# A change to a kernel

A Trainium2 kernel in raw Bass. Each change is traced through the code before it is run; then its result is given, and at the end why.

## The inputs

From the reference program:

~~~python
D_MODEL = 1024
BATCH = 1
SEQ = 512
DEPTH = 2
GRID_W = 64
CTX_LEN = 256
HEAD_DIM = 64
MIX_HALF = D_MODEL // 2
N_MOD = 9
D_FF = ((8 * D_MODEL // 3 + 127) // 128) * 128
EPS = 1e-6
ROPE_THETA = 10000.0
NEG = -1e30
N_EVEN = (DEPTH + 1) // 2
N_ODD = DEPTH // 2
A_HEADS = MIX_HALF // HEAD_DIM
A_KV_HEADS = A_HEADS // 4
WINDOW = 128
A_BLOCK = 128
A_W = A_HEADS * HEAD_DIM
A_KV = A_KV_HEADS * HEAD_DIM
B_GROUPS = MIX_HALF // HEAD_DIM
B_CHUNK = 128
B_W = B_GROUPS * HEAD_DIM
EVEN_SPLIT = [A_W, A_W + A_KV, A_W + 2 * A_KV, A_W + 2 * A_KV + B_W]
EVEN_IN = A_W + 2 * A_KV + 2 * B_W
EVEN_MIX = A_W + B_W
POOL_WINDOWS = (2, 4, 8, 16)
C_GROUPS = len(POOL_WINDOWS)
C_W = MIX_HALF
C_GROUP_W = C_W // C_GROUPS
D_HEADS = MIX_HALF // HEAD_DIM
D_W = D_HEADS * HEAD_DIM
NA_ROWS = 8
NA_COLS = 16
ODD_SPLIT = [C_W, C_W + D_W, C_W + 2 * D_W]
ODD_IN = C_W + 3 * D_W
ODD_MIX = C_W + D_W
DEPTH_2 = 1
HEAD_DIM_2 = 128
DN_HEADS = D_MODEL // 256
CONV_WIDTH = 4
CHUNK = 64
def setup_inputs(seed=0):
    out = dict(first_inputs(seed))
    for name, value in second_inputs(seed + 1).items():
        if name != "x":
            out[name + "_2"] = value
    return out
def setup_inputs(seed=0):
    import zlib
    import numpy as np
    out = dict(_drawn_inputs(seed))
    spreads = {}
    factors = {'ctx': 2.836,
     'a_q_gain': 8.0,
     'a_k_gain': 8.0,
     'a_sink': 8.0,
     'b_v_gain': 7.67,
     'b_bias': 3.44,
     'c_scale': 2.851,
     'd_q_gain': 8.0,
     'd_k_gain': 8.0,
     'd_rpb': 8.0,
     'norm_w_2': 5.685,
     'dn_dt_bias_2': 8.0,
     'dn_norm_w_2': 8.0,
     'q_norm_w_2': 8.0,
     'k_norm_w_2': 8.0}
    for name, (base, spread) in spreads.items():
        noise = np.random.default_rng([zlib.crc32(name.encode()), seed]).standard_normal(out[name].shape)
        drawn = base * np.exp(spread * noise) if base else spread * noise
        out[name] = jnp.asarray(drawn.astype(out[name].dtype))
    for name, factor in factors.items():
        out[name] = (out[name] * factor).astype(out[name].dtype)
    return out
~~~

## The kernel

This version passes the check below. Parts that the changes do not touch are left out, as marked.

~~~python
import concourse.bass as bass
from concourse import mybir
import numpy as np
from contextlib import ExitStack
P = 128
D = 1024
KD = D // P
TX, TC = 512, 256
T = TX + TC
TZ = T + 2
ZROW = T + 64
SHIFT = T
# ... lines 13 to 42 left out
class Tile:
    def __init__(self, n, stage, k):
        self.n, self.stage, self.k = n, stage, k
        self.words = {"ada": 2 * 512, "mod": D}.get(stage.name, stage.chunks * P)
# ... lines 47 to 86 left out
def build(nc, t):
# ... lines 88 to 95 left out
    with ctx:
# ... lines 97 to 101 left out
        def sb(name, at, shape, dt=f32):
# ... lines 103 to 112 left out
        R_AT = region(R_SIZE)
        SCR_AT = region(words(4, T))
# ... lines 115 to 122 left out
        scr = sb("scr", SCR_AT, [4, T])
        ident = small("ident", [P])
        ones = small("ones", [P])
# ... lines 126 to 132 left out
        eps_c = small("eps_c", [4])
# ... lines 134 to 138 left out
        ncol = small("ncol", [T // P])
        ssx = small("ssx", [T // P])
# ... lines 141 to 146 left out
        psum = ctx.enter_context(nc.psum_tensor("psum", [P, 4096], f32))
# ... lines 148 to 153 left out
        cb = sb("cb", R_AT + words(18, T), [2, D])
        xin = sb("xin", ZH_AT, [6, D])
        adaw = sb("adaw", R_AT, [12, 1024])
        xsq = sb("xsq", SCR_AT, [2, D])
        rf = sb("rf", R_AT + words(23, T), [T])
# ... lines 159 to 232 left out
        outb = sb("outb", R_AT + words(10240), [4, D])
        made = {}
        def S(name):
            if name not in made:
                made[name] = ctx.enter_context(nc.semaphore(name))
            return made[name]
        raw_loaded = [S(f"raw_loaded{c}") for c in range(NRAW)]
        w_hi, w_lo, tile_done, drained = S("w_hi"), S("w_lo"), S("tile_done"), S("drained")
        silu_done, gate_scaled = S("silu_done"), S("gate_scaled")
# ... lines 242 to 276 left out
        def zcol(a):
            at = TC + a * P if a < TX // P else a * P - TX
            return slice(at, at + P)
# ... lines 280 to 303 left out
        def split_hi(act, n):
# ... lines 305 to 309 left out
            nc.scalar.activation(wh[:, wslot(n), 0:w], raw[:, n % NRAW, 0:w], ACT.Copy).then_inc(w_hi, 1)
# ... lines 311 to 320 left out
        def chunk_products(stage, n, q, xh, xl):
            at = TILES[n].slot * stage.pitch
            for j, (w, x) in enumerate(((wh, xh), (wh, xl), (wl, xh))):
                for s, e, to in stage.segs:
                    last = nc.tensor.matmul(
                        psum[:, at + to:at + to + e - s],
# ... lines 327 to 373 left out
        def drain_to(dve, stage, dst, lead=0, norm=None, then=None):
            def use(n, k):
                if norm is not None and k == 0:
                    norm_factors(dve, norm)
                dve.wait_ge(tile_done, done(n))
                for g, s, e, a in stage.parts:
                    to = TC if g == 0 else 0
                    ins = nc.vector.tensor_tensor(dst[:, k, lead + s:lead + e], acc(n, a, a + e - s),
                                                  rf[:, to:to + e - s], ALU.mult)
                if stage.biased:
                    link(dve, "dve", ins)
                    for g, s, e, a in stage.parts:
                        ins = nc.vector.tensor_scalar(dst[:, k, lead + s:lead + e], dst[:, k, lead + s:lead + e],
                                                      acc(n, SHIFT + g, SHIFT + g + 1), None, ALU.add)
                ins.then_inc(drained, 1)
                if then:
                    then(n, k)
            dve_tiles(dve, stage, use)
        def residual(dve, stage, gate, n, k):
            dve.wait_ge(tile_done, done(n))
            for g, s, e, a in stage.parts:
                x, col = acc(n, a, a + e - s), gate(k, g)
                if col is None:
                    last = nc.vector.tensor_tensor(h[:, k, s:e], x, h[:, k, s:e], ALU.add)
                else:
                    last = nc.vector.scalar_tensor_tensor(h[:, k, s:e], x, col, h[:, k, s:e],
                                                          ALU.mult, ALU.add)
            last.then_inc(drained, 1)
        def drain_residual(dve, stage, gate, norm=None, split=None):
            def use(n, k):
                residual(dve, stage, gate, n, k)
                if k >= 1:
                    if split:
                        operand_lo(dve, norm, k - 1, split)
                    if norm is not None:
                        add_squares(dve, norm, k - 1, stage.tokens)
            dve_tiles(dve, stage, use)
            if split:
                operand_lo(dve, norm, KD - 1, split)
            if norm is not None:
# ... lines 414 to 422 stand in the diff
        def norm_scale(k):
            if k == 6:
                return lambda c, g: cols[:, NW2 + c:NW2 + c + 1]
            layer, kind = NORM_SHIFT[k]
            return lambda c, g: amul[:, layer, kind // 3, c, g:g + 1]
        def norm_parts(k):
            return PARTS_OF["full"] if NORM_TOKENS[k] == T else PARTS_OF["x+"]
        def square(act, k, c, tokens):
            if c >= 2:
                act.wait_ge(n_add, KD * (k - 1) + c - 1)
            nc.scalar.activation(scr[:, c % 2, 0:tokens], h[:, c, 0:tokens], ACT.Square).then_inc(n_sq, 1)
        def add_squares(dve, k, c, tokens):
            dve.wait_ge(n_sq, KD * (k - 1) + c + 1)
            s = scr[:, SQ_ALL, 0:tokens]
            if c == 0:
                nc.vector.tensor_copy(s, scr[:, 0, 0:tokens]).then_inc(n_add, 1)
            else:
                dve.wait_ge(n_add, KD * (k - 1) + c)
                nc.vector.tensor_tensor(s, s, scr[:, c % 2, 0:tokens], ALU.add).then_inc(n_add, 1)
        def shift_cols(k, c):
            layer, kind = NORM_SHIFT[k]
            return (slice(c, c + 4), mod[:, layer, kind, c:c + 4, :])
        def shifts_before(k, c):
            return 2 * k + c // 4 + 1
        def operand_hi(act, k, c):
            if c % 4 == 0 and k in NORM_SHIFT:
                act.wait_ge(mod_done, MOD_OF_NORM[k] + (2 if k == 0 and c else 0))
                to, m = shift_cols(k, c)
                nc.scalar.activation(zh[:, to, SHIFT:TZ], m, ACT.Copy).then_inc(shift_hi, 1)
            for g, s, e, a in norm_parts(k):
                last = nc.scalar.activation(zh[:, c, a:a + e - s], h[:, c, s:e], ACT.Copy, scale=norm_scale(k)(c, g))
            last.then_inc(n_hi, 1)
        def operand_lo(dve, k, c, scale):
            if c % 4 == 0 and k in NORM_SHIFT:
                dve.wait_ge(shift_hi, shifts_before(k, c))
                to, m = shift_cols(k, c)
                nc.vector.tensor_tensor(zl[:, to, SHIFT:TZ], m, zh[:, to, SHIFT:TZ], ALU.subtract)
            dve.wait_ge(n_hi, KD * k + c + 1)
            for g, s, e, a in norm_parts(k):
                last = nc.vector.scalar_tensor_tensor(zl[:, c, a:a + e - s], h[:, c, s:e], scale(c, g),
                                                      zh[:, c, a:a + e - s], ALU.mult, ALU.subtract)
            last.then_inc(n_z, 1)
        def next_operand(act, k, stage):
            def use(n, c):
                act.wait_ge(drained, DR[n])
                operand_hi(act, k, c)
                square(act, k, c, stage.tokens)
            return use
        def squares_of(act, k, stage):
            def use(n, c):
                act.wait_ge(drained, DR[n])
# ... lines 474 to 506 stand in the diff
                        side=lambda q: beside(pe, k, q))
        def beside(pe, k, q):
            if k == 0 and q == 0:
# ... lines 510 to 515 stand in the diff
                last = nc.tensor.matmul(psum[:, NSUM + a:NSUM + a + 1], scr[:, SQ_ALL, a * P:(a + 1) * P],
                                        ones[:, 0:1], start=True, stop=True)
            last.then_inc(n_sum, 1)
            pe.wait_ge(n_r, k + 1)
            for a in range(tokens // P):
                last = nc.tensor.matmul(psum[:, NPS + a * P:NPS + (a + 1) * P],
# ... lines 522 to 528 stand in the diff
            for c in range(KD):
                act.wait_ge(n_t, c + 1)
                nc.scalar.activation(scr[:, c % 2, 0:tokens], scr[:, c % 2, 0:tokens], ACT.Identity,
                                     bias=bias(c, 0), scale=scale(c, 0)).then_inc(n_zf, 1)
                act.wait_ge(n_zf, c + 1)
                nc.scalar.activation(zh[:, c, TC:T], scr[:, c % 2, 0:tokens], ACT.Copy).then_inc(n_hi, 1)
        def norm_dve(dve, k, tokens):
# ... lines 536 to 542 stand in the diff
            scaled(0)
            scaled(1)
            for c in range(KD):
                dve.wait_ge(n_hi, KD * k + c + 1)
                nc.vector.tensor_tensor(zl[:, c, TC:T], scr[:, c % 2, 0:tokens],
                                        zh[:, c, TC:T], ALU.subtract).then_inc(n_z, 1)
                if c + 2 < KD:
                    dve.wait_ge(n_z, KD * k + c + 1)
                    scaled(c + 2)
        hid_hi, hid_done = S("hid_hi"), S("hid_done")
        NORM_OF_FFN = [0, 2, 3, 5]
        AFTER_FFN = [1, 3, 4, 6]
        def modcol(layer, kind):
            return lambda c, g: mod[:, layer, kind, c, g:g + 1]
        def mulcol(layer, s):
            return lambda c, g: amul[:, layer, s, c, g:g + 1]
        def ffn_parts(f):
            return [(ST[f"ffn{f}_up{i}"], ST[f"ffn{f}_down{i}"], f * NJ + at) for i, (at, _) in enumerate(PARTS)]
        def ffn_pe(pe, f):
            k = NORM_OF_FFN[f]
            if f == 3:
                norm_pe(pe, k, TX)
            for up, down, pairs in ffn_parts(f):
                if pairs > f * NJ:
                    products(pe, up, zh, zl)
                elif f < 3:
                    products(pe, up, zh, zl, **beside_first(pe, k))
                else:
                    products(pe, up, zh, zl, ready=lambda q: pe.wait_ge(n_z, KD * k + q + 1))
                products(pe, down, hidh, hidl, own_ready=lambda q: pe.wait_ge(hid_done, pairs + q + 1))
        def ffn_act(act, f):
            k, layer, s = NORM_OF_FFN[f], f // 2, 2 * (f % 2)
            if f == 3:
                norm_act(act, k, TX, mulcol(layer, s), modcol(layer, 3 * s))
            for up, down, pairs in ffn_parts(f):
                def silu(n, j):
# ... lines 579 to 582 left out
                    to = scr[:, j // 2 % 2, :]
                    if f == 3:
                        act.wait_ge(tile_done, done(n))
                        last = nc.scalar.activation(to[:, 0:TX], acc(n, 0, TX), ACT.Silu)
                    else:
                        act.wait_ge(gate_scaled, pairs + j // 2 + 1)
                        for g, _, _, a in up.parts:
                            part = to[:, a:a + (TX, TC)[g]]
                            last = nc.scalar.activation(part, part, ACT.Silu,
                                                        bias=gshift[:, j // 2 % 2, g:g + 1])
# ... lines 593 to 595 left out
        def ffn_dve(dve, f):
# ... lines 597 to 600 left out
            for up, down, pairs in ffn_parts(f):
                def hidden(n, j):
                    jj, b = j // 2, j // 2 % 2
                    p, gate = scr[:, 2 + b, 0:tok], scr[:, b, 0:tok]
                    if f < 3:
                        if pairs == f * NJ and j == 0:
                            norm_factors(dve, k)
                        dve.wait_ge(tile_done, done(n))
                        to = p if j % 2 else gate
                        ins = nc.vector.tensor_tensor(to, acc(n, 0, T), rf[:, 0:T], ALU.mult)
# ... lines 611 to 633 left out
                dve.wait_ge(mod_done, 18 * layer + 2 * (3 * s + 2) + 2)
# ... lines 635 to 637 left out
        def bc(ap, shape):
            return ap.unsqueeze(2).to_broadcast(shape)
        def mid(ap, n):
            return ap.unsqueeze(1).to_broadcast([P, n, ap.shape[-1]])
        chain = {}
        def link(eng, name, ins):
            chain[name] = chain.get(name, 0) + 1
            ins.then_inc(S(name + "_chain"), 1)
            eng.wait_ge(S(name + "_chain"), chain[name])
        consts = S("consts_loaded")
        x_in, x_sq = [S(f"x_loaded{a}") for a in range(3)], S("x_squares")
        ada_in = [S(f"ada_loaded{b}") for b in range(ADA_START // 2)]
        first_loads = [(csc, "csc"), (ident, "c_ident")]
        first_in = S("first_loaded")
        const_loads = [(ones, "c_ones"), (sel64, "c_sel64"), (sel128, "c_sel128"), (perm_a, "c_perm_a"),
                       (perm_b, "c_perm_b"), (eps_c, "c_eps"), (ngain, "ngain"),
                       (cols, "cols"), (adab, "adab")]
        ada_row, ada_tr, scc_hi, scc_lo, silu_c = [S(x) for x in
            ("ada_row", "ada_tr", "silu_c_hi", "silu_c_lo", "silu_c")]
        x_tr, x_cp = S("x_transposed"), [S("x_copied_act"), S("x_copied_dve")]
        ADA_ORDER = [(0, b) for b in (0, 2, 1, 3)] + [(0, b) for b in range(4, 18)] + [(1, b) for b in range(18)]
        cb_in, cb_silu = S("c_rows_loaded"), S("c_rows_silu")
# ... lines 660 to 669 left out
        def mod_rows(dve, n):
# ... lines 671 to 679 left out
            for g in range(both):
                last = nc.vector.scalar_tensor_tensor(w if g == both - 1 else psum[:, MOD_AT:MOD_AT + D], w, 1.0,
# ... lines 682 to 689 left out
        def mod_finish(dve, layer, kind, c, both, ins):
# ... lines 691 to 699 left out
            ins.then_inc(mod_done, 1)
        def ada_pe(pe, j):
            b = j // 4
            at = ADA_ACC + b % 2 * 512
# ... lines 704 to 719 left out
        def ada_columns(pe, b):
            pe.wait_ge(ada_row, b + 1)
            for i in range(4):
                m = MT + b % 4 * 16 + i * 4
                last = nc.tensor.transpose(psum[:, m:m + 4], adarow[0:4, b % 2, i * P:(i + 1) * P], ident[0:4, 0:4])
            last.then_inc(ada_tr, 1)
        def ada_hi(act, h):
# ... lines 727 to 730 left out
            nc.scalar.activation(wh[:, wslot(n), :], adaw[:, n % 12, :], ACT.Copy).then_inc(w_hi, 1)
# ... lines 732 to 736 left out
        def ada_sums(act, b):
# ... lines 738 to 740 left out
            at = ADA_ACC + b % 2 * 512
            nc.scalar.activation(adarow[0:4, b % 2, :], psum[0:4, at:at + 512], ACT.Copy).then_inc(ada_row, 1)
        def ada_mod(dve, b):
# ... lines 744 to 747 left out
            both = psum[:, MT + b % 4 * 16:MT + b % 4 * 16 + 16].rearrange("p (c n) -> p c n", n=4)
# ... lines 749 to 760 left out
        def start_pe(pe):
            pe.wait_ge(first_in, 16 * len(first_loads))
            for a in range(6):
# ... lines 764 to 766 left out
                for c in range(KD):
                    last = nc.tensor.transpose(psum[:, a % 2 * 1024 + c * P:a % 2 * 1024 + (c + 1) * P],
                                               xin[:, a, c * P:(c + 1) * P], ident[:])
# ... lines 770 to 781 left out
        def start_act(act):
# ... lines 783 to 785 left out
            nc.scalar.activation(scc4[:, :, 0:2], scc[:, :, 0:2], ACT.Copy).then_inc(scc_hi, 1)
            for a in (0, 2, 4):
# ... lines 788 to 790 left out
                nc.scalar.activation(xsq[:, 0, :], xin[:, a, :], ACT.Square, accum_out=ssx[:, a:a + 1]).then_inc(x_sq, 1)
                act.wait_ge(x_tr, a + 1)
                nc.scalar.activation(*x_copy(a), ACT.Copy).then_inc(x_cp[0], 1)
# ... lines 794 to 816 left out
        def start_dve(dve):
# ... lines 818 to 820 left out
            scale = norm_scale(0)
            for a in (1, 3, 5):
# ... lines 823 to 825 left out
                nc.vector.scalar_tensor_tensor(xsq[:, 1, :], xin[:, a, :], 1.0, xin[:, a, :], ALU.mult, ALU.mult,
                                               accum_out=ssx[:, a:a + 1]).then_inc(x_sq, 1)
# ... lines 828 to 836 left out
            operand_lo(dve, 0, 0, scale)
            operand_lo(dve, 0, 1, scale)
            ada_lo(dve, 6)
            operand_lo(dve, 0, 2, scale)
# ... lines 841 to 843 left out
            operand_lo(dve, 0, 3, scale)
            split_lo(dve, ADA_START + 1)
            ada_mod(dve, 3)
            for c in range(4, KD):
                operand_lo(dve, 0, c, scale)
        hn_sq, hn_mm, hn_sd, hn_r, hn_bc, hn_n, hn_rot, hn_tmp, hn_f = [S("head_" + x) for x in
# ... lines 850 to 853 left out
        class Group:
# ... lines 855 to 867 left out
            def factors(self, it, a):
                if self.heads == 2:
                    return self.sq[:, it.k % 2, a * P:(a + 1) * P]
                return self.rr[:, 0, it.at + a:it.at + a + 1].to_broadcast([P, P])
        groups, counts = {}, {"k": 0, "r": 0}
        hn_rep = S("head_repeated")
# ... lines 874 to 892 left out
        def head_spread(pe, gr, i):
# ... lines 894 to 900 left out
            for a in range(it.tokens // P):
                last = nc.tensor.matmul(spread_at(gr, it)[:, a * P:(a + 1) * P], gr.factors(it, a), ident[:],
# ... lines 903 to 931 left out
        def head_roots(act, gr):
            act.wait_ge(hn_mm, gr.items[-1].k + 1)
            nc.scalar.activation(gr.rr[:, 0, 0:gr.total], psum[:, gr.sums:gr.sums + gr.total], ACT.Sqrt,
                                 bias=eps_c[:, 0:1], scale=gr.mean).then_inc(hn_sd, 1)
        def heads_act(act, name, squared=0, fill=None):
# ... lines 937 to 943 left out
            if gr.heads == 2:
                act.wait_ge(hn_r, gr.number + 1)
                for i, it in enumerate(gr.items):
# ... lines 947 to 949 left out
                    nc.scalar.activation(gr.sq[:, it.k % 2, 0:it.tokens].rearrange("p (n d) -> p n d", n=n),
                                         gr.rr[:, 0, it.at:it.at + n].unsqueeze(2).to_broadcast([P, n, 64]),
                                         ACT.Copy).then_inc(hn_rep, 1)
        def head_reciprocals(dve, gr):
            dve.wait_ge(hn_sd, gr.number + 1)
            nc.vector.reciprocal(gr.rr[:, 0, 0:gr.total], gr.rr[:, 0, 0:gr.total]).then_inc(hn_r, 1)
# ... lines 956 to 993 left out
        scr_sq, scr_rr = scr[:, 0:2, :], scr[:, 2:4, :]
# ... lines 995 to 1006 left out
        at_qk, at_s, at_e, at_p, at_t, at_pc, at_pv, at_hi, at_o = [S("att_" + x) for x in
            ("scores", "scores_read", "exp", "probs", "transposed", "probs_t", "pv", "out_hi", "out")]
        O0 = 3072
        class Unit:
            def __init__(self, keys, segs, vals, out, scale, s, pt, c0=0, sink=None, before=None):
                self.keys, self.segs, self.vals, self.out, self.scale = keys, segs, vals, out, scale
# ... lines 1013 to 1031 left out
        def att_pe(pe, name, fill=None):
            us = units[name]
            lag = us[0].lag
            for i in range(len(us) + lag + 1):
# ... lines 1036 to 1042 left out
                if lag <= i < len(us) + lag:
# ... lines 1044 to 1047 left out
                    for j in range(len(u.vals)):
                        last = nc.tensor.transpose(psum[:, u.pt0 + j * P:u.pt0 + (j + 1) * P],
                                                   u.probs(u.c0 + j * P, P), ident[:])
# ... lines 1051 to 1062 left out
        def att_act(act, name, fill=None):
            us = units[name]
            lag = us[0].lag
            for i in range(len(us) + lag + 1):
                if lag <= i < len(us) + lag:
# ... lines 1068 to 1071 left out
                    nc.scalar.activation(u.pt[:, u.u % 2, 0:len(u.vals) * P],
                                         psum[:, u.pt0:u.pt0 + len(u.vals) * P], ACT.Copy).then_inc(at_pc, 1)
                if i < len(us):
# ... lines 1075 to 1077 left out
                    e = nc.scalar.activation(u.probs(u.c0, w), u.probs(u.c0, w),
                                             ACT.Exp, bias=nmx[:, k:k + 1], accum_out=rsum[:, k:k + 1])
                    if u.sink is not None:
                        e = nc.scalar.activation(esink[:, k:k + 1], u.sink, ACT.Exp, bias=nmx[:, k:k + 1])
                    e.then_inc(at_e, 1)
                if i > lag and len(us[i - lag - 1].out) == 3:
                    u = us[i - lag - 1]
                    act.wait_ge(at_pv, u.u + 1)
                    nc.scalar.activation(u.out[1], u.output(), ACT.Copy).then_inc(at_hi, 1)
                if fill:
                    fill(ATT_FILLS[i])
        def att_dve(dve, name, hi_before, fill=None):
            us = units[name]
            lag = us[0].lag
            def scale_scores(u):
# ... lines 1093 to 1098 left out
                for c, cw, m, *own in u.segs:
                    scale = own[0] if own else u.scale
                    if m is None:
                        ins = nc.vector.tensor_scalar(u.probs(c, cw), u.scores(c, cw), scale, None, ALU.mult)
                    else:
                        ins = nc.vector.scalar_tensor_tensor(u.probs(c, cw), u.scores(c, cw), scale, m,
# ... lines 1105 to 1113 left out
            def divide(u):
# ... lines 1115 to 1119 left out
                link(dve, "dve", nc.vector.reciprocal(rinv[:, k:k + 1], rsum[:, k:k + 1]))
# ... lines 1121 to 1138 left out
        ev_loaded, ev_mask_in = S("ev_loaded"), S("ev_mask_loaded")
        gelu_done, v_tr, v_cp = S("gelu_done"), S("v_transposed"), S("v_copied")
        vv_tr, vv_cp, mx_mm, mx_d, mx_hi, cat_lo = [S(x) for x in
# ... lines 1142 to 1151 left out
        def ev_units():
            us = []
            for hd in range(8):
# ... lines 1155 to 1161 left out
                for n in range(6):
                    s = slice(n * P, (n + 1) * P)
                    out = (r, zh[r, hd // 2, zcol(n)], zl[r, hd // 2, zcol(n)])
                    if n < 4:
# ... lines 1166 to 1173 left out
                        us.append(Unit(keys=keys, c0=c0, segs=[(c0, w, ev_mask[:, c0:c0 + w])],
                                            scale=0.125, vals=[val(x) for x in tiles], sink=sink,
                                            out=out, s=ev_s, pt=ev_pt))
                    else:
                        us.append(Unit(keys=[(q[:, s], k[:, TX:T], 0, 256)], segs=[(0, 256, None)],
                                            scale=0.125, vals=[val(4), val(5)], sink=sink, out=out,
# ... lines 1180 to 1183 left out
        def even_pe(pe):
            products(pe, EI, zh, zl, **beside_first(pe, 1))
            pe.wait_ge(drained, all_drained(EI))
            for a in range(6):
                last = nc.tensor.transpose(psum[:, 3072 + a * P:3072 + (a + 1) * P],
                                           ev[:, 6, a * P:(a + 1) * P], ident[:])
# ... lines 1190 to 1192 left out
            for a in range(6):
                if a >= 2:
                    pe.wait_ge(vv_cp, a - 1)
                for m in range(4):
                    last = nc.tensor.transpose(psum[:, a % 2 * 512 + m * P:a % 2 * 512 + (m + 1) * P],
                                               ev[:, 11 + m, a * P:(a + 1) * P], ident[:])
# ... lines 1199 to 1215 left out
            products(pe, EO, zh, zl, freed=z_free)
        def even_act(act):
# ... lines 1218 to 1227 left out
            for a in range(6):
                act.wait_ge(vv_tr, a + 1)
                nc.scalar.activation(vvt[:, a, :], psum[:, a % 2 * 512:a % 2 * 512 + 512], ACT.Copy)\
                    .then_inc(vv_cp, 1)
            for a in range(6):
                act.wait_ge(mx_d, a + 1)
                nc.scalar.activation(zh[:, 4:8, zcol(a)],
                                     scr[:, a % 2, 0:512].rearrange("p (m n) -> p m n", m=4), ACT.Copy)\
# ... lines 1236 to 1244 left out
            for c in range(KD):
                if c < KD - 1:
                    act.wait_ge(z_free, c + 1)
# ... lines 1248 to 1251 left out
        def even_dve(dve):
# ... lines 1253 to 1261 left out
            for a in range(6):
                dve.wait_ge(mx_mm, a + 1)
                b = scr[:, a % 2, 0:512].rearrange("p (m n) -> p m n", m=4)
# ... lines 1265 to 1271 left out
                nc.vector.tensor_tensor(zl[:, 4:8, zcol(a)], b, zh[:, 4:8, zcol(a)],
# ... lines 1273 to 1276 left out
            dve.wait_ge(mod_done, 12)
# ... lines 1278 to 1281 left out
                residual(dve, EO, lambda c, g: mod[:, 0, 5, c, g:g + 1], n, k)
                if k >= 2:
                    add_squares(dve, 2, k - 2, T)
            dve_tiles(dve, EO, out_tile)
            for c in (KD - 2, KD - 1):
                operand_lo(dve, 2, c, norm_scale(2))
            for c in (KD - 2, KD - 1):
                add_squares(dve, 2, c, T)
        OX, OKV, OO = ST["od_in_x"], ST["od_in_kv"], ST["od_out"]
        od_loaded = S("od_loaded")
        nb_in = [S("nb_loaded0"), S("nb_loaded1")]
        ovt_tr, ovt_cp, pool_in, pool_mm, pool_hi, pool_lo = [S(x) for x in
            ("odv_transposed", "odv_copied", "pooled", "pool_sum", "pool_hi", "pool_lo")]
        def od_units():
            us = []
            for hd in range(8):
                r = slice(hd % 2 * 64, hd % 2 * 64 + 64)
                m = hd // 2
                for n in range(4):
                    s = slice(n * P, (n + 1) * P)
                    q = ox[r, 4 + m, s]
                    off = (NA_R - 1 - 2 * n) * GW
                    before = None
                    if n == 0:
                        def before(dve, hd=hd):
                            dve.wait_ge(nb_in[hd % 2], 16 * (hd // 2 + 1))
                    us.append(Unit(keys=[(q, okv[r, m, 0:TX], 0, TX), (q, okv[r, m, TX:T], TX, TC)],
                                        segs=[(0, TX, nbias[:, hd % 2, off:off + TX]), (TX, TC, None)],
                                        scale=0.125, before=before, s=od_s, pt=od_pt,
                                        vals=[ovt[:, a, m * P:(m + 1) * P] for a in range(6)],
                                        out=(r, zh[r, 4 + m, zcol(n)], zl[r, 4 + m, zcol(n)])))
            return us
        GW, NA_R = 64, 8
# ... lines 1315 to 1321 stand in the diff
            for hd in range(8):
                if hd >= 2:
                    pool.wait_ge(at_s, NU_EVEN + 4 * (hd - 1))
                pool.dma_start(nbias[:, hd % 2, :], t["nbias"][hd]).then_inc(nb_in[hd % 2], 16)
        def odd_pe(pe):
            products(pe, OX, zh, zl, **beside_first(pe, 4))
            products(pe, OKV, zh, zl)
            pe.wait_ge(drained, all_drained(OKV))
            for a in range(6):
                if a >= 2:
                    pe.wait_ge(ovt_cp, a - 1)
                for m in range(4):
                    last = nc.tensor.transpose(psum[:, 3072 + a % 2 * 512 + m * P:3072 + a % 2 * 512 + (m + 1) * P],
                                               okv[:, 4 + m, a * P:(a + 1) * P], ident[:])
                last.then_inc(ovt_tr, 1)
            pe.wait_ge(od_loaded, 32)
            for g in range(4):
                pe.wait_ge(pool_in, g + 1)
                nc.tensor.matmul(psum[:, g * 512:g * 512 + TX], wpool[:, g, :], ox[:, g, :],
                                 start=True, stop=True).then_inc(pool_mm, 1)
            pe.wait_ge(pool_lo, 4)
            heads_pe(pe, "odd")
            after_heads(pe, "odd")
            pe.wait_ge(ovt_cp, 6)
            att_pe(pe, "odd")
            pe.wait_ge(at_o, NU_ODD)
            products(pe, OO, zh, zl)
        def odd_act(act):
            act_tiles(act, OX, lambda n, k: norm_roots(act, 4) if k == 0 else None)
            act_tiles(act, OKV)
            for g in range(4):
                act.wait_ge(pool_mm, g + 1)
                nc.scalar.activation(zh[:, g, TC:T], psum[:, g * 512:g * 512 + TX], ACT.Copy,
                                     scale=cols[:, CS + g:CS + g + 1]).then_inc(pool_hi, 1)
# ... lines 1356 to 1359 left out
        def odd_dve(dve):
# ... lines 1361 to 1396 left out
            dve.wait_ge(mod_done, 30)
# ... lines 1398 to 1401 left out
        dn_loaded, conv_d, conv_s, ba_mm, ba_w, z_silu, gates_d, dn_fin, dn_hi, dn_lo = [S(x) for x in
            ("dn_loaded", "conv_done", "conv_silu", "ba_sum", "ba_split", "z_silu", "decay_done",
             "dn_gated", "dn_hi", "dn_lo")]
        s_zero, dmask_loaded, x_out, x_back = [S(x) for x in
            ("state_zero", "dn_masks_loaded", "x_put_away", "x_taken_back")]
        g_sig, sz_silu = S("gates_sig"), S("swz_silu")
        BA0, BAR = 1024, 1536
        ba_rows, ba_cp = S("ba_rows"), S("ba_rows_copied")
# ... lines 1410 to 1447 left out
                    split_lo(dve, s.n[k] + AHEAD)
                if q == s.chunks - 1:
                    run.late.append((s, k))
        def finish(run, step):
            while run.left():
                step(4)
            step(0)
        GATES0, HEADS, STATE, OUT0, OUT1 = 10, 8, 1, 5, 5
        LV = range(1, 6)
        pe_n = ([(s, "col") for s in (0, 1)] + [(s, x) for s in (0, 1) for x in ("row", "kk", "tm")] +
                [(0, "ut"), (1, "ut")] +
                [(s, f"{x}{lv}") for lv in LV for x in ("x", "tu") for s in (0, 1)] + [(0, "uw"), (1, "uw")] +
                [(0, "ws0"), (0, "up0"), (0, "ws1"), (0, "up1"), (1, "ws0"), (0, "o"), (1, "up0"), (1, "ws1"),
                 (1, "up1"), (1, "o")])
        act_n = ([(s, "gc") for s in (0, 1)] + [(s, x) for s in (0, 1) for x in ("eg", "er", "et")] +
                 [(0, "tt"), (1, "tt")] +
                 [(s, f"x{lv}") for lv in LV for s in (0, 1)] + [(s, x) for x in ("uw", "o") for s in (0, 1)])
        dve_n = ([(0, "gb"), (1, "gb")] +
                 [(s, x) for s in (0, 1) for x in ("dl", "be", "et", "el", "lt", "vb", "u1", "c1")] +
                 [(s, x) for lv in LV for x in ([f"c{lv + 1}"] if lv < 5 else []) + [f"u{lv}+"] for s in (0, 1)] +
                 [(s, x) for s in (0, 1) for x in ("v0", "s0", "v1", "s1")])
        dve_n = [y for s, x in dve_n for y in
                 ([(s, "tt" + x[1])] if x in ("u1+", "u2+", "u3+", "u4+") else []) +
                 [(s, "tu" + x[1]) if x[-1] == "+" else (s, x)]]
        dp, da, dd = Steps(S("dn_pe"), pe_n), Steps(S("dn_act"), act_n), Steps(S("dn_dve"), dve_n)
        def bank(b, n=512):
            return psum[:, b * 512:b * 512 + n]
        def bank4(b):
            return bank(b).rearrange("p (h n) -> p h n", h=4)
        scratch = t["out"].rearrange("(p a) (b d) -> p (a b) d", p=P, b=2)
        def dn_pool(pool):
            pool.wait_ge(drained, all_drained(ST["ffn3_down2"]))
            pool.dma_start(scratch, h[:, :, 0:TX]).then_inc(x_out, 16)
# ... lines 1481 to 1487 stand in the diff
            return lambda steps, name, a: eng.wait_ge(steps.sem, steps.at(a, name))
        GCOL, ROW, BET, KK, KQ, KT, VT = 7, 2, 3, 4, 5, 6, 7
        XB, UB, TB = (2, 5), (3, 6), (4, 7)
        def dn_cols_pe(pe, pair):
            w = waiter(pe)
            for a in pair:
                if a and a % 2 == 0:
                    w(dd, "s1", a - 1)
                    w(da, "o", a - 1)
                g4 = dncol[:, GG, a * 4:a * 4 + 4]
                c = bank(GCOL, 16)[:, a % 2 * 8:a % 2 * 8 + 8]
                nc.tensor.matmul(c[:, 0:4], CUM, g4, start=True, stop=True)
                nc.tensor.matmul(c[:, 4:8], BLK, g4, start=True, stop=True).then_inc(dp.sem, 1)
        def dn_head_pe(pe, a):
            w, buf = waiter(pe), dnbs[a % 2]
            tok = slice(4 + a * P, 4 + (a + 1) * P)
            w(dd, "gb", a)
            if a % 2:
                w(dd, "lt", a - 1)
            for hd in range(4):
                nc.tensor.matmul(bank4(ROW)[:, hd], buf["xx"][:, hd], CUM, start=True, stop=True)
                last = nc.tensor.matmul(bank4(BET)[:, hd], buf["uc"][:, hd], ident[:], start=True, stop=True)
            last.then_inc(dp.sem, 1)
            for hd in range(4):
                q, k = dn[:, hd, tok], dn[:, 4 + hd, tok]
                nc.tensor.matmul(bank4(KK)[:, hd], k, k, start=True, stop=True)
                last = nc.tensor.matmul(bank4(KQ)[:, hd], k, q, start=True, stop=True)
            last.then_inc(dp.sem, 1)
            if a % 2:
                w(dd, "vb", a - 1)
            else:
                w(da, "gc", a + 1)
            for hd in range(4):
                nc.tensor.transpose(bank4(KT)[:, hd], dn[:, 4 + hd, tok], ident[:])
                last = nc.tensor.transpose(bank4(VT)[:, hd], dn[:, 8 + hd, tok], ident[:])
            last.then_inc(dp.sem, 1)
        def dn_invert_pe(pe, pair):
            w = waiter(pe)
            for a in pair:
# ... lines 1527 to 1529 left out
                for hd in range(4):
                    last = nc.tensor.transpose(bank4(ROW + a % 2)[:, hd], dnbs[a % 2]["uu"][:, hd], ident[:])
# ... lines 1532 to 1621 left out
        def dn_pair_act(act, pair, fill):
            w = waiter(act)
            def run(out, in_, f=ACT.Copy, **kw):
# ... lines 1625 to 1647 left out
            for a in pair:
                w(dp, "uw", a)
                nc.scalar.activation(dnbs[a % 2]["xx"][:], bank4(TB[a % 2]), ACT.Copy)
# ... lines 1651 to 1656 left out
        def dn_pair_dve(dve, pair, fill):
# ... lines 1658 to 1667 left out
            for a in pair:
# ... lines 1669 to 1696 left out
                done(tt(buf["uu"][:], mid(ident[:, :], 4), buf["uc"][:], ALU.subtract), "u1", a)
# ... lines 1698 to 1727 left out
        def dn_pe(pe):
# ... lines 1729 to 1747 left out
            for a in range(4):
                last = nc.tensor.transpose(psum[:, BA0 + a * NBA:BA0 + (a + 1) * NBA],
                                           drr[0:NBA, 1, a * P:(a + 1) * P], ident[0:NBA, 0:NBA])
# ... lines 1751 to 1766 left out
        def dn_act(act):
# ... lines 1768 to 1781 left out
            nc.scalar.activation(wbah[:], wba[:], ACT.Copy).then_inc(ba_w, 1)
# ... lines 1783 to 1801 left out
            nc.scalar.activation(dncol[:, SPE, :], dncol[:, SPE, :], ACT.Ln, bias=eps_c[:, 1:2]).then_inc(sp_s, 1)
# ... lines 1803 to 1810 left out
            nc.scalar.activation(odnh[:], dz[:], ACT.Copy).then_inc(dn_hi, 1)
        sp_s, sp_d = S("softplus_act"), S("softplus_dve")
# ... lines 1813 to 1817 left out
        def drain_gate(dve):
            def use(s, k):
                n = s.n[k]
                dve.wait_ge(tile_done, done(n))
                nc.vector.tensor_tensor(gate_room(k), halves(acc(n, 0, TX)), halves(rf[:, TC:T]),
                                        ALU.mult).then_inc(drained, 1)
            return use
        def dn_dve(dve):
# ... lines 1826 to 1856 left out
            nc.vector.tensor_tensor(drr[0:NBA, 1, :], psum[0:NBA, BAR:BAR + TX], rf[0:NBA, TC:T],
# ... lines 1858 to 1888 left out
        sw_loaded, svt_tr, svt_cp = S("sw_loaded"), S("swv_transposed"), S("swv_copied")
        sw_sq, sw_sum, sw_root, sw_rr, sw_spr, sw_kn, sw_rot, sw_part, sw_rope_done = [S("swa_" + x) for x in
            ("sq", "sum", "root", "r", "spread", "k_normed", "rotated", "rot_parts", "roped")]
        permq_done = S("swa_perms")
# ... lines 1893 to 1896 left out
        def blocks(ap):
            return ap.rearrange("p (b j i) -> p b j i", b=4, j=4)
        def sw_units(hd):
            us = []
            x = sx[hd % 2]
            for b in range(4):
# ... lines 1903 to 1906 left out
                scale = [swr[:, hd % 2, 4 * g + b:4 * g + b + 1] for g in range(3)]
                sg = [(0, TX, near, scale[0]), (TX, P, smask[:, 7, :], scale[1]),
                      (TX + P, P, smask[:, 8, :], scale[2])]
                out = oswa[:, hd, :].rearrange("p (i j b) -> p b j i", j=4, b=4)[:, b]
                us.append(Unit(keys=keys, segs=sg, scale=None, s=sw_s, pt=sw_pt,
# ... lines 1912 to 1937 left out
        def sw_drain(dve, hd, n, m):
            dve.wait_ge(tile_done, done(n))
            nc.vector.tensor_tensor(blocks(sx[hd % 2][:, m, :]), order(acc(n, 0, TX)), order(rf[:, TC:T]),
# ... lines 1941 to 1966 left out
        def swa_pe(pe):
# ... lines 1968 to 1971 left out
            for hd in range(4):
# ... lines 1973 to 1978 left out
                for g in range(3):
                    if hd + g:
                        pe.wait_ge(svt_cp, 3 * hd + g)
                    for a in range(4):
                        last = nc.tensor.transpose(psum[:, SW_VT + a * P:SW_VT + (a + 1) * P],
                                                   x[:, 6 + g, a * P:(a + 1) * P], ident[:])
                    last.then_inc(svt_tr, 1)
                    fill(VT_FILL)
                for i in range(4):
                    if i < 3:
# ... lines 1989 to 1991 left out
                        for a in range(4):
                            c = SW_SPREAD[i % 2] + a * P
                            last = nc.tensor.matmul(psum[:, c:c + P],
                                                    swr[:, hd % 2, 12 + 4 * i + a:13 + 4 * i + a].to_broadcast([P, P]),
                                                    ident[:], start=True, stop=True)
# ... lines 1997 to 2009 left out
        def swa_act(act):
# ... lines 2011 to 2020 left out
            for hd in range(4):
# ... lines 2022 to 2025 left out
                nc.scalar.activation(swr[:, hd % 2, 0:12], psum[:, SW_SUMS:SW_SUMS + 12], ACT.Sqrt,
                                     bias=eps_c[:, 3:4], scale=1.0)
                nc.scalar.activation(swr[:, hd % 2, 12:24], psum[:, SW_SUMS + 12:SW_SUMS + 24], ACT.Sqrt,
                                     bias=eps_c[:, 0:1], scale=1.0 / P).then_inc(sw_root, 1)
                for g in range(3):
                    act.wait_ge(svt_tr, 3 * hd + g + 1)
                    nc.scalar.activation(svt[:, g], psum[:, SW_VT:SW_VT + TX].rearrange("p (a n) -> p a n", a=4),
                                         ACT.Copy).then_inc(svt_cp, 1)
# ... lines 2034 to 2039 left out
        def swa_dve(dve):
# ... lines 2041 to 2044 left out
            def drain(s, k):
# ... lines 2046 to 2051 left out
                elif s is SZ:
                    dve.wait_ge(tile_done, done(n))
                    nc.vector.tensor_tensor(szt[:, k, :], acc(n, 0, TX), rf[:, TC:T], ALU.mult).then_inc(drained, 1)
# ... lines 2055 to 2057 left out
            for hd in range(4):
# ... lines 2059 to 2062 left out
                nc.vector.reciprocal(swr[:, hd % 2, :], swr[:, hd % 2, :]).then_inc(sw_rr, 1)
# ... lines 2064 to 2083 left out
        sz_m, os_hi, os_lo, mg_d, mg_hi, mg_lo, o_tr, o_cp, o_st = [S(x) for x in
# ... lines 2085 to 2088 left out
        def tail_pe(pe):
# ... lines 2090 to 2092 left out
            def transpose_chunk(c):
# ... lines 2094 to 2096 left out
                for a in range(4):
                    to = row_bank(c // 4, a) + c % 4 * P
                    last = nc.tensor.transpose(psum[:, to:to + P], h[:, c, a * P:(a + 1) * P], ident[:])
# ... lines 2100 to 2107 left out
        def tail_act(act):
            act.wait_ge(drained, all_drained(SZ))
            nc.scalar.activation(szt[:], szt[:], ACT.Silu).then_inc(sz_silu, 1)
            def sigmoid_of(n, k):
                if k == 1:
                    act.wait_ge(sz_m, 1)
                    nc.scalar.activation(osh[:], oswa[:], ACT.Copy).then_inc(os_hi, 1)
# ... lines 2115 to 2117 left out
            def upper(n, k):
                act.wait_ge(mg_d, k + 1)
                nc.scalar.activation(zh[:, k, TC:T], gs[:, k, :], ACT.Copy).then_inc(mg_hi, 1)
            act_tiles(act, BS, upper)
            def copy_rows(half):
                for a in range(4):
                    act.wait_ge(o_tr, 4 * half + a + 1)
                    nc.scalar.activation(outb[:, a, half * 512:half * 512 + 512],
                                         psum[:, row_bank(half, a):row_bank(half, a) + 512], ACT.Copy).then_inc(o_cp, 1)
            act_tiles(act, OU, lambda n, k: copy_rows(0) if k == 5 else None)
            copy_rows(1)
        gs_sig = S("gates_swa_sig")
        def tail_dve(dve):
            def gates(n, k):
# ... lines 2132 to 2139 left out
                nc.vector.tensor_tensor(gs[:, k, :], acc(n, 0, TX), rf[:, TC:T], ALU.mult).then_inc(drained, 1)
# ... lines 2141 to 2227 left out
def shape_constants():
    f = np.float32
    i = np.arange(P)
    c = {"c_ident": np.eye(P, dtype=f), "c_ones": np.ones((P, P), f)}
# ... lines 2232 to 2264 left out
    j, at = i // 32, i % 32 * 16 + i // 32 * 4
# ... lines 2266 to 2284 left out
def lay_out(inp):
    f = {k: np.asarray(v) for k, v in inp.items()}
    a = shape_constants()
    a["xin"] = np.ascontiguousarray(np.concatenate([f["x"][0], f["ctx"][0]]).reshape(6, P, D).transpose(1, 0, 2))
# ... lines 2289 to 2292 left out
    rows = f["ada_w"].transpose(0, 2, 1).reshape(2 * NMOD * KD, P, D)
    a["mod_w"] = np.ascontiguousarray(rows[ADA_START:])
    a["c_rows"] = np.ascontiguousarray(np.broadcast_to(np.stack([f["c"][0], f["c_ctx"]]), (P, 2, D)))
    a["adab"] = np.ascontiguousarray(f["ada_b"].reshape(2, NMOD * KD, P).transpose(2, 0, 1))
    a["ngain"] = np.ascontiguousarray(f["norm_g"].reshape(2, 3, KD, P).transpose(3, 0, 1, 2))
    gu, wd = f["ffn_w_gu"].reshape(4, D, 2 * DFF), f["ffn_w_down"].reshape(4, DFF, D)
    up = np.stack([np.stack([tiles(g[:, :DFF], KD), tiles(g[:, DFF:], KD)], 1) for g in gu])
    a["wup"] = np.ascontiguousarray(up.reshape(4, 2 * NJ, P, D))
    for i, (at, pairs) in enumerate(PARTS):
# ... lines 2302 to 2322 left out
    qkv = w2[:, 2056:2056 + 4608].reshape(D, 3, 3, 4, P)
    a["w2_sw"] = np.stack([tiles(qkv[:, :, :, hd].reshape(D, 9 * P), KD) for hd in range(4)])
# ... lines 2325 to 2342 left out
def kernel(**inputs):
# ... lines 2344 to 2349 left out
    t["out"] = nc.dram_tensor("out_x", (TX, D), mybir.dt.float32, kind="ExternalOutput").ap()
    build(nc, t)
    r = run_bass_kernel_spmd(nc, [{"in_" + k: v for k, v in arrays.items()}], core_ids=[0])
    return np.asarray(r.results[0]["out_x"]).reshape(1, TX, D)
~~~

## The check

Each version is built for the chip and then run in the instruction-level simulator with its race detector on. The run must end, and the outputs must be finite and agree with the reference within bounds. A version can fail by a data race, a semaphore race, a deadlock, NaN or inf, wrong values, a read of memory that it has not written, or a refusal by the build. The simulator fills memory that was never written with NaN and refuses most reads of bytes that still belong to an earlier tile. The race detector takes semaphore waits and drains, with what follows from them, as order. Queue order serves between TensorE's matmuls and transposes, except in the row-tile case below; on another engine it does not order a compute instruction's write after an earlier compute instruction's read, whatever the distance. It also counts as data races, when nothing orders them, two engines on one PSUM bank and 32-partition quadrant, reads included; two matmuls from different row tiles of one tiling mode into one bank and quadrant; and two Pool instructions in which different Q7 cores both read or both write the same 16 partitions, the cores being counted from each operand's start partition. A wait on an engine's compute instruction covers its earlier compute instructions. Most reads of SBUF or PSUM bytes last written under another tensor's name are refused, padding included.

## Change 1, to the kernel above

~~~diff
--- before.py
+++ after.py
@@ -414,9 +414,9 @@
                 add_squares(dve, norm, KD - 1, stage.tokens)
         n_sq, n_add, n_sum, n_sd, n_r, n_t, n_zf, n_hi, n_z = [S(x) for x in
             ("norm_sq", "norm_added", "norm_sum", "norm_sd", "norm_r", "norm_t", "norm_zf", "norm_hi", "norm_z")]
-        n_spr, mod_done, shift_hi, z_free = S("norm_spread"), S("mod_done"), S("shift_hi"), S("z_free")
+        n_rf, n_spr, mod_done, shift_hi, z_free = S("norm_factors"), S("norm_spread"), S("mod_done"), S("shift_hi"), S("z_free")
         SQ_ALL = 2
-        NPS, NSUM, MT, ADA_ACC, MOD_AT = 2048, 3072, 2816, 3072, 3072
+        NPS, NSUM, MT, ADA_ACC, MOD_AT, NCOL = 2048, 3072, 2816, 3072, 3072, 2944
         MOD_OF_NORM = {0: 2, 1: 10, 2: 16, 3: 22, 4: 28, 5: 34}
         NORM_TOKENS = {0: T, 1: T, 2: T, 3: T, 4: T, 5: TX, 6: TX}
         NORM_SHIFT = {0: (0, 0), 1: (0, 3), 2: (0, 6), 3: (1, 0), 4: (1, 3)}
@@ -474,33 +474,37 @@
                 square(act, k, c, stage.tokens)
             return use
         def norm_sums(pe, k):
-            if k == 0:
-                pe.wait_ge(x_sq, 6)
-                for a in range(T // P):
-                    to = NPS + zcol(a).start
-                    last = nc.tensor.matmul(psum[:, to:to + P], ssx[:, a:a + 1].to_broadcast([P, P]), ident[:],
-                                            start=True, stop=True)
+            if k:
+                pe.wait_ge(n_add, KD * k)
+                for a in range(NORM_TOKENS[k] // P):
+                    last = nc.tensor.matmul(psum[:, NCOL + a:NCOL + a + 1], scr[:, SQ_ALL, a * P:(a + 1) * P],
+                                            ones[:, 0:1], start=True, stop=True)
                 last.then_inc(n_sum, 1)
-                return
-            pe.wait_ge(n_add, KD * k)
-            for g, s, e, a in norm_parts(k):
-                for i in range(s, e, 256):
-                    to = NPS + a + i - s
-                    last = nc.tensor.matmul(psum[:, to:to + 256], ones[:], scr[:, SQ_ALL, i:i + 256],
-                                            start=True, stop=True)
-            last.then_inc(n_sum, 1)
+        def norm_spread(pe, k):
+            pe.wait_ge(n_r, k + 1)
+            for a in range(NORM_TOKENS[k] // P):
+                to = NPS + zcol(a).start
+                last = nc.tensor.matmul(psum[:, to:to + P], ncol[:, a:a + 1].to_broadcast([P, P]), ident[:],
+                                        start=True, stop=True)
+            last.then_inc(n_spr, 1)
         def norm_first(k):
             return TC if NORM_TOKENS[k] == TX else 0
         def norm_roots(act, k):
-            act.wait_ge(n_sum, k + 1)
+            blocks = NORM_TOKENS[k] // P
+            if k:
+                act.wait_ge(n_sum, k)
+            else:
+                act.wait_ge(x_sq, 6)
+            nc.scalar.activation(ncol[:, 0:blocks], psum[:, NCOL:NCOL + blocks] if k else ssx[:], ACT.Sqrt,
+                                 bias=eps_c[:, 0:1], scale=1.0 / D).then_inc(n_sd, 1)
+            act.wait_ge(n_spr, k + 1)
             at = norm_first(k)
-            nc.scalar.activation(rf[:, at:T], psum[:, NPS + at:NPS + T], ACT.Sqrt,
-                                 bias=eps_c[:, 0:1], scale=1.0 / D).then_inc(n_sd, 1)
+            nc.scalar.activation(rf[:, at:T], psum[:, NPS + at:NPS + T], ACT.Copy).then_inc(n_rf, 1)
         def norm_factors(dve, k):
-            at = norm_first(k)
+            blocks = NORM_TOKENS[k] // P
             dve.wait_ge(n_sd, k + 1)
-            nc.vector.reciprocal(rf[:, at:T], rf[:, at:T]).then_inc(n_r, 1)
-            dve.wait_ge(n_r, k + 1)
+            nc.vector.reciprocal(ncol[:, 0:blocks], ncol[:, 0:blocks]).then_inc(n_r, 1)
+            dve.wait_ge(n_rf, k + 1 if k < 5 else k)
         SUMS_BEHIND = {0: 4, 1: 2, 2: 3, 3: 2, 4: 3, 6: 3}
         def beside_first(pe, k):
             return dict(ready=lambda q: pe.wait_ge(n_z, KD * k + q + 1),
@@ -510,6 +514,8 @@
                 ada_columns(pe, 3)
             if q == SUMS_BEHIND[k]:
                 norm_sums(pe, k)
+            if q == SUMS_BEHIND[k] + 2:
+                norm_spread(pe, k)
         def norm_pe(pe, k, tokens):
             pe.wait_ge(n_add, KD * k)
             for a in range(tokens // P):
@@ -522,7 +528,7 @@
                                         ncol[:, a:a + 1].to_broadcast([P, P]), ident[:], start=True, stop=True)
             last.then_inc(n_spr, 1)
         def norm_act(act, k, tokens, scale, bias):
-            act.wait_ge(n_sum, k + 1)
+            act.wait_ge(n_sum, k)
             nc.scalar.activation(ncol[:, 0:tokens // P], psum[:, NSUM:NSUM + tokens // P], ACT.Sqrt,
                                  bias=eps_c[:, 0:1], scale=1.0 / D).then_inc(n_sd, 1)
             act.wait_ge(mod_done, MOD_OF_NORM[k])
@@ -536,7 +542,7 @@
             factors = psum[:, NPS:NPS + tokens]
             dve.wait_ge(n_sd, k + 1)
             nc.vector.reciprocal(ncol[:, 0:tokens // P], ncol[:, 0:tokens // P]).then_inc(n_r, 1)
-            dve.wait_ge(n_spr, 1)
+            dve.wait_ge(n_spr, k + 1)
             def scaled(c):
                 nc.vector.tensor_tensor(scr[:, c % 2, 0:tokens], h[:, c, 0:tokens],
                                         factors, ALU.mult).then_inc(n_t, 1)
@@ -1315,7 +1321,7 @@
         add_units("odd", od_units())
         NU_ODD = total["u"]
         def odd_pool(pool):
-            pool.wait_ge(n_sum, 5)
+            pool.wait_ge(n_sum, 4)
             pool.wait_ge(tile_done, done(OX.n[0] - 1))
             pool.dma_start(wpool[:], t["wpool"]).then_inc(od_loaded, 16)
             pool.dma_start(pcnt[:], t["c_pcnt"]).then_inc(od_loaded, 16)
@@ -1481,7 +1487,7 @@
             pool.wait_ge(tile_done, done(DI.n[0] - 1))
             pool.dma_start(wconv[:], t["wconv"]).then_inc(dn_loaded, 16)
             pool.dma_start(wba[:], t["wba"]).then_inc(dn_loaded, 16)
-            pool.wait_ge(n_sum, 7)
+            pool.wait_ge(n_sum, 6)
             pool.dma_start(dmask[:], t["c_dmask"]).then_inc(dmask_loaded, 16)
         MASKT, CUM, BLK = dmask[:, 0, :], dmask[:, 1, :], dmask[:, 2, :]
         def waiter(eng):
~~~

### Trace

1. Hunks in order.
- Semaphore `n_rf` is added, and PSUM constant `NCOL` = 2944 (bank 5, words 2560..3071).
- `norm_sums` does nothing for k=0. Otherwise it writes 6 or 4 columns at NCOL and increments `n_sum`. New `norm_spread` writes NPS (banks 4 and 5) and increments `n_spr`. `norm_roots` takes a small Sqrt into `ncol`, then copies NPS to `rf`. `norm_factors` takes the reciprocal of `ncol` and waits on `n_rf`.
- `beside` calls the spread two chunks after the sums.
- `norm_act` waits `n_sum` k, and `norm_dve` waits `n_spr` k+1.
- The two pool waits on `n_sum` drop by one.

2. Counts of `n_sum`. k=0 gives none; k=1..4 give 1..4; `norm_pe` at k=5 gives 5; k=6 gives 6. `act.wait_ge(n_sum, k)` asks 1, 2, 3, 4, then 5 in `norm_act`, then 6. `odd_pool` formerly asked 5 for k=4 and now asks 4; `dn_pool` formerly asked 7 for k=6 and now asks 6. Each waits for the same event as before.

3. Counts of `n_sd`, `n_r` and `n_spr`. Each gets one increment per k: 0..4 from the new path, the sixth from `norm_pe`/`norm_act`/`norm_dve` at k=5, the seventh at k=6. The waits ask k+1 throughout. The old `n_spr` wait of 1 in `norm_dve` would now be met at once, but the diff asks 6, which only the k=5 spread reaches. `n_rf` gets no increment at k=5, so it reads 5 after k=4 and 6 after k=6; `k + 1 if k < 5 else k` asks 1..5 and then 6. Exact.

4. Is the arithmetic right? For k≥1, `scr[:, SQ_ALL, a*P:(a+1)*P]` is stationary, [128 x 128], and `ones[:, 0:1]` is moving, so the output row is the token and its value the sum over the feature partitions. `n_add` at KD*k covers the chunk sums. For k=0, `ssx[:, a]` is already a per-row sum over D, since `xin[:, a, :]` has token rows on partitions. Sqrt has scale 1/D and bias eps; the reciprocal follows. The spread's output is sum over p of ncol[p]*ident[p,n] = ncol[n] on every partition, the wanted layout. `zcol(0)` starts at 256, `zcol(3)` at 640, `zcol(4)` at 0, `zcol(5)` at 128; the NPS columns are 2304, 2688, 2048 and 2176. No 128-wide write crosses the bank edge at 2560. For k=6, blocks 0..3 fill 2304..2815, and ACT copies `at`=256 to 768, exactly these. Values agree with the old ones up to rounding.

5. Bounds and operands. NCOL ends at 2950, above NPS's end 2816 and MT's end 2880, below 3072. `ncol` and `ssx` both have T//P = 6 columns, and `ssx[:]` is [P,6], matching blocks = 6 at k=0. ACT reading PSUM or SBUF is legal, as is fp32 PE output. Each `start=True` clears the has_written bits of its bank, but nothing in NCOL, NPS or MT accumulates over several matmuls; the earlier norm path already cleared banks 4 and 5 in this interval.

6. Does bank 5 collide? The Trainium skill's PSUM page makes any two engines on one bank and quadrant a collision. PE writes NCOL at q=SUMS_BEHIND, where the old code wrote NPS up to 2815, also bank 5, after the same `n_add` wait. ACT reads NCOL after `n_sum`. PE's next printed write there is the spread, behind `n_r`; `n_r` comes after DVE's `n_sd` wait, fired by that ACT read. ACT reads NPS after `n_spr`. At k=0 DVE's MT read in `ada_mod(dve, 3)` comes before `operand_lo` of chunk 4, and PE passes `n_z` 5 before q=4, hence before the spread at q=6; `n_r` comes later still. Ordered.

7. After the spread PE runs on into further tiles while ACT copies from NPS. Could a tile slot lie in banks 4 or 5? Slots and their frees are in omitted lines. The former version also left ACT reading NPS after `n_sum` while PE ran on, and its read ended before DVE's first drain; the new read ends before that drain too, through `n_rf`. A slot reused behind that drain stays covered. A fresh slot there cannot be settled from the print, though a first write to it with no drain would have met the old read as well.

8. Races on SBUF. `ncol`: for k = 0..3 ACT writes for k+1 only after `n_spr` k+1, waited on by ACT itself in the previous roots; this covers PE's read, which followed DVE's reciprocal. At k=5 `norm_act` follows `n_spr` 5 in the same way. `rf`: ACT's copy waits `n_spr`, behind `n_r`, which is issued by DVE after its older uses of `rf` and so covers them. DVE's new reads wait `n_rf`. The dropped DVE wait on `n_r` guarded a read of `rf` it had just written; DVE no longer writes `rf`, and PE waits `n_r` for `ncol`.

9. `scr` at the handover: PE's read of SQ_ALL fires `n_sum`, ACT passes it, `n_sd` follows, DVE waits. DVE may then write `scr`. At k=0 PE reads no `ssx`; ACT waits `x_sq` 6, three increments from ACT and three from DVE, all six required. DVE gets ACT's `xsq` write ordered through `n_sd` 1.

10. Deadlock. PE now halts within the first tile: q = 6, 4, 5, 4, 5 for k=0..4 and 5 for k=6, all below 8 chunks. It waits for DVE's reciprocal. `drain_to` calls `norm_factors` before `dve.wait_ge(tile_done, done(n))`, and `hidden` does so too. DVE must first finish `operand_lo` up to chunk 7, fed by ACT's `n_hi`, and the last `add_squares`. ACT does the operand work before roots; `odd_act` calls roots at k == 0. ACT stops on `n_spr`, whose chain is Sqrt, DVE, PE, with Sqrt already issued. In `odd_act` no tile_done wait is printed before it.

11. Could DVE, before `norm_factors`, need a weight half that ACT issues only after roots, or a slot freed by the first tile? `act_tiles`, `dve_tiles` and most of the call sites for ffn, even and dn stages are omitted. The old DVE already waited on an ACT Sqrt there, so DVE reaching that point before ACT's later splits is not shown impossible. In `ffn_act`, lines 579 to 582 are hidden. The risk remains, without a printed fault.

12. At k=5 the path is separate: PE sums to NSUM, ACT waits 5, DVE gives `n_r` 6, PE spreads, `n_spr` reaches 6, DVE reads. No wait in it depends on `n_rf`. That part completes.

13. Weighing: all printed counts, layouts and banks close. The riskiest new access is ACT's Copy of NPS into `rf`, closed by `act.wait_ge(n_spr, k + 1)` before it and `dve.wait_ge(n_rf, ...)` after it. The riskiest wait is PE's on `n_r` within the first tile, closed by `norm_factors` standing ahead of the tile_done wait. A pass is forecast, with a hidden-order deadlock as the main alternative.

Verdict before the run: it passes the check (chance of passing: 83 in 100).

### Result

The version passed the check. It also gave the right result on a Trainium2 chip.

## Why change 1 passed

A near version deadlocked:

~~~text
DeadlockException: Deadlock detected!
simulate(): machine quiescent with 10 timeline(s) still parked — deadlock:
  Core 0: PL waits for PE, PE waits for DVE, DVE waits for PL.
  Core 0: PL is stuck at I-1305 (EventSemaphore, just before kernel.py:1326): norm_sum (Sem112) is 4 and must be >= 5. PE I-24381 (Matmult, kernel.py:522) would add 1, but comes 1074 instructions after I-23172, where PE is stuck; 1 more instruction would add to it.
[cut]
~~~

From that version to this one:

~~~diff
--- before.py
+++ after.py
@@ -1322,5 +1322,5 @@
         NU_ODD = total["u"]
         def odd_pool(pool):
-            pool.wait_ge(n_sum, 5)
+            pool.wait_ge(n_sum, 4)
             pool.wait_ge(tile_done, done(OX.n[0] - 1))
             pool.dma_start(wpool[:], t["wpool"]).then_inc(od_loaded, 16)
@@ -1488,5 +1488,5 @@
             pool.dma_start(wconv[:], t["wconv"]).then_inc(dn_loaded, 16)
             pool.dma_start(wba[:], t["wba"]).then_inc(dn_loaded, 16)
-            pool.wait_ge(n_sum, 7)
+            pool.wait_ge(n_sum, 6)
             pool.dma_start(dmask[:], t["c_dmask"]).then_inc(dmask_loaded, 16)
         MASKT, CUM, BLK = dmask[:, 0, :], dmask[:, 1, :], dmask[:, 2, :]
~~~

Dropping the k = 0 sums takes one increment off `n_sum`. `norm_sums` now adds nothing at k = 0, so the counter reads k after norm k: 4 after norm 4, 5 after `norm_pe` at k = 5, 6 after norm 6. Every absolute wait had to fall by one. `pool.wait_ge(n_sum, 4)` in `odd_pool` and `pool.wait_ge(n_sum, 6)` in `dn_pool` do so, as do the waits in `norm_roots` and `norm_act`.

The near version kept 5 and 7 in the two Pool waits. Its message says `norm_sum` is 4 and must be at least 5, and that the next increment is PE I-24381, the k = 5 sum, 1074 instructions after I-23172, where PE is stuck. Pool therefore never issues the loads of `wpool`, `pcnt` and `nbias`. DVE waits for Pool and PE for DVE; which DVE wait it is stays unnamed, likely one on `od_loaded` in left-out lines. The 7 in `dn_pool` could not be met either, since only 6 increments exist; no run reached it.

The rule comes from the code: on a semaphore raised by 1 each time by the compute instructions of one engine, as `n_sum` is by PE's matmuls, an absolute wait reaches exactly the awaited event when it equals the number of increments up to that event. The new PE wait on `n_r` is safe because `norm_factors` stands ahead of the `tile_done` wait, as `drain_to` and `hidden` print.

The trace in hindsight. The forecast was right. Step 2 decided it: it recounted `n_sum` through norm 6 and matched both Pool waits, the very lines that the near version had wrong. Steps 3 and 10 counted the other semaphores and the PE wait in the first tile. Steps 7 and 11 rested on left-out lines, for the tile slots in banks 4 and 5 and for the order inside `act_tiles` and `dve_tiles`; step 10 also leaned on their order. The passing check leaves no race or deadlock there that it could detect, and the chip gave the right result too.

To carry over. When a change removes one increment of a counting semaphore, recount every absolute wait on it in all engines' streams, the distant ones on the Pool queue included.
